# A change to a kernel

A Trainium2 kernel in raw Bass for eight cores. Each change is traced through the code before it is run; then its result is given, and at the end why.

## The inputs

From the reference program:

~~~python
D_MODEL = 2048
BATCH = 32
SEQ = 256
DEPTH = 1
DEC_BATCH = 8
DEC_SEQ = 1024
GRID_W = 64
D_MIX = D_MODEL
D_CHUNK = D_MIX // 2
D_SSM = D_MIX - D_CHUNK
CHUNK = 128
CHUNK_HEADS = 8
CHUNK_HEAD_DIM = D_CHUNK // CHUNK_HEADS
SSM_GROUP = 16
N_SSM_GROUPS = D_SSM // SSM_GROUP
SSM_STATE = 64
D_IN = 2 * D_CHUNK + D_SSM
D_FF = 4 * D_MODEL
N_MOD = 6
EPS = 1e-6
DT_MIN = 1e-3
DT_MAX = 1e-1
def setup_inputs(seed: int = 0) -> dict:
    key = jax.random.key(seed)
    ks = jax.random.split(key, 32)
    f32 = jnp.float32
    nrm = lambda k, shape, s: jax.random.normal(k, shape, f32) * s
    gain = lambda k, shape: 1.0 + 0.02 * jax.random.normal(k, shape, f32)
    lam_im_base = math.pi * jnp.arange(SSM_STATE, dtype=f32)
    return {
        "x_prompt": nrm(ks[0], (BATCH, SEQ, D_MODEL), 1.0),
        "x_sample": nrm(ks[1], (DEC_BATCH, DEC_SEQ, D_MODEL), 1.0),
        "state_ssm": nrm(ks[2], (DEC_BATCH, DEPTH, 2, 2, N_SSM_GROUPS, SSM_STATE), 0.3),
        "c": nrm(ks[3], (DEC_BATCH, D_MODEL), 1.0),
        "c_ctx": nrm(ks[4], (D_MODEL,), 1.0),
        "w_ada": nrm(ks[5], (DEPTH, D_MODEL, N_MOD * D_MODEL), 0.5 * D_MODEL ** -0.5),
        "b_ada": nrm(ks[6], (DEPTH, N_MOD * D_MODEL), 0.02),
        "g_pre_mix": gain(ks[7], (DEPTH, D_MODEL)),
        "w_in": nrm(ks[8], (DEPTH, D_MODEL, D_IN), D_MODEL ** -0.5),
        "chunk_w_s": nrm(ks[9], (DEPTH, CHUNK_HEADS, CHUNK, CHUNK), CHUNK ** -0.5),
        "chunk_b_s": gain(ks[10], (DEPTH, CHUNK_HEADS, CHUNK)),
        "chunk_g_v": gain(ks[11], (DEPTH, D_CHUNK)),
        "ssm_lam_re": -0.5 + 0.01 * jax.random.normal(ks[12], (DEPTH, 2, N_SSM_GROUPS, SSM_STATE), f32),
        "ssm_lam_im": lam_im_base + 0.01 * jax.random.normal(ks[13], (DEPTH, 2, N_SSM_GROUPS, SSM_STATE), f32),
        "ssm_log_dt": jax.random.uniform(ks[14], (DEPTH, 2, N_SSM_GROUPS), f32, math.log(DT_MIN), math.log(DT_MAX)),
        "ssm_b_re": nrm(ks[15], (DEPTH, 2, N_SSM_GROUPS, SSM_STATE, SSM_GROUP), (2 * SSM_GROUP) ** -0.5),
        "ssm_b_im": nrm(ks[16], (DEPTH, 2, N_SSM_GROUPS, SSM_STATE, SSM_GROUP), (2 * SSM_GROUP) ** -0.5),
        "ssm_c_re": nrm(ks[17], (DEPTH, 2, N_SSM_GROUPS, SSM_GROUP, SSM_STATE), 2.0 ** -0.5),
        "ssm_c_im": nrm(ks[18], (DEPTH, 2, N_SSM_GROUPS, SSM_GROUP, SSM_STATE), 2.0 ** -0.5),
        "ssm_d": nrm(ks[19], (DEPTH, D_SSM), 0.5),
        "w_glu": nrm(ks[20], (DEPTH, D_SSM, D_SSM), D_SSM ** -0.5),
        "b_glu": nrm(ks[21], (DEPTH, D_SSM), 0.02),
        "g_out_a": gain(ks[22], (DEPTH, D_CHUNK)),
        "g_out_b": gain(ks[23], (DEPTH, D_SSM)),
        "w_out": nrm(ks[24], (DEPTH, D_MIX, D_MODEL), D_MIX ** -0.5),
        "g_post_mix": gain(ks[25], (DEPTH, D_MODEL)),
        "g_pre_ffn": gain(ks[26], (DEPTH, D_MODEL)),
        "w_ff1": nrm(ks[27], (DEPTH, D_MODEL, D_FF), D_MODEL ** -0.5),
        "w_ff2": nrm(ks[28], (DEPTH, D_FF, D_MODEL), D_FF ** -0.5),
        "g_post_ffn": gain(ks[29], (DEPTH, D_MODEL)),
    }
~~~

## The kernel

This version passes the check below. Parts that the changes do not touch are left out, as marked.

~~~python
import contextlib
import math
import numpy as np
import concourse.bass as bass
import concourse.mybir as mybir
from concourse.bass_utils import run_bass_kernel_spmd
F32 = mybir.dt.float32
BF16 = mybir.dt.bfloat16
I32 = mybir.dt.int32
AF = mybir.ActivationFunctionType
ALU = mybir.AluOpType
AX = mybir.AxisListType
EPS = 1e-6
NCORES = 8
TWO_PI = 2.0 * math.pi
ENGINES = ("pe", "act", "dve", "pool", "sp")
class Count:
    def __init__(self, sem, known, step=1):
        self.sem, self.known, self.step, self.n, self.at = sem, known, step, 0, {}
    def inc(self, inst, name=None):
        self.n += self.step
        inst.then_inc(self.sem, self.step)
        if name is not None:
            self.at[name] = self.n
# ... lines 25 to 32 left out
def build():
# ... lines 34 to 71 left out
    PS = [st.enter_context(nc.psum_tensor("PS%d" % i, [128, 512], F32)) for i in range(8)]
    def words(a, n):
        return SB[:, a:a + n]
    A_HT, A_W, A_V, A_RING, A_WORK, A_MISC = 0, 16384, 24576, 32768, 36864, 50816
    taken = {}
    def carve(base, n):
        o = taken.get(base, 0)
        taken[base] = o + n
        return words(base + o, n)
# ... lines 81 to 85 left out
    ONESF = carve(A_MISC, 128)
    VEC = carve(A_MISC, 192)
    MODT = carve(A_MISC, 192).rearrange("p (k v) -> p k v", v=2)
    SCM = carve(A_MISC, 32).rearrange("p (k v) -> p k v", v=2)
    SCF = carve(A_MISC, 32).rearrange("p (k v) -> p k v", v=2)
    SCT = carve(A_MISC, 16).bitcast(BF16).rearrange("p (k v) -> p k v", v=2)
    EPSC = carve(A_MISC, 1)
    HPI = carve(A_MISC, 1)
    SMALL = carve(A_MISC, 240)
    BNS = words(A_MISC + taken[A_MISC], 192).rearrange("p (t a b) -> p t a b", t=8, a=4)
# ... lines 96 to 101 stand in the diff
    GPOST = VEC[:, 160:192].rearrange("p (w k) -> p w k", w=2)
    def smcol(i, n=1):
        return SMALL[:, i:i + n]
    HT = [words(A_HT + u * 8192, 8192).bitcast(BF16).rearrange("p (k n) -> p k n", k=16) for u in range(2)]
    WV = [words(A_W + j * 4096, 4096).bitcast(BF16).rearrange("p (k n) -> p k n", k=16) for j in range(2)]
    VH = words(A_V, 8192).bitcast(BF16).rearrange("p (u h n) -> p u h n", u=2, h=8)
    RINGV = [words(A_RING + i * 1024, 1024).bitcast(BF16).rearrange("p (k n) -> p k n", k=16) for i in range(4)]
    XS = [words((A_W if i < 4 else A_V) + (i % 4) * 2048, 2048) for i in range(8)]
# ... lines 110 to 116 left out
    taken[A_W] = 4096
    YT = [carve(A_W, 512) for _ in range(2)]
    SQA = carve(A_W, 512)
    ACCA = [carve(A_W, 512) for _ in range(4)]
# ... lines 121 to 128 left out
    QQ = [carve(A_WORK, 1024).bitcast(BF16).rearrange("p (d w n) -> p d w n", d=2, w=2) for _ in range(2)]
# ... lines 130 to 133 left out
    assert taken[A_WORK] <= A_MISC - A_WORK
    YG = [words(A_HT + u * 8192, 8192).rearrange("p (o n) -> p o n", o=8) for u in range(2)]
    YGB = [words(A_W + u * 4096, 4096).bitcast(BF16).rearrange("p (o n) -> p o n", o=8) for u in range(2)]
    WG = words(A_RING, 4096).bitcast(BF16).rearrange("p (k n) -> p k n", k=8)
    MTB = YGB
# ... lines 139 to 145 stand in the diff
    HTU = [[VH[:, u, h, :] for h in range(8)] + [MTB[u][:, o, :] for o in range(8)] for u in range(2)]
    WO = [words(a, 4096).bitcast(BF16).rearrange("p (k n) -> p k n", k=16)
          for a in (A_WORK, A_WORK + 4096, A_HT, A_HT + 4096)]
    MO = [words((A_HT if t < 4 else A_WORK) + (t % 4) * 2048, 2048) for t in range(8)]
    A_H1 = A_HT + 8192
    ATV = [words(A_H1, 2048).bitcast(BF16), words(A_H1 + 2048, 2048).bitcast(BF16)]
# ... lines 152 to 158 left out
    MIX = [RING2[1], ATV[1].bitcast(F32)]
# ... lines 160 to 208 left out
    for G in range(NG):
# ... lines 210 to 216 left out
    def C(name, step=1):
        if name not in counts:
            if name not in sems:
                sems[name] = st.enter_context(nc.semaphore(name))
            counts[name] = Count(sems[name], known.get(name, {}), step)
        return counts[name]
# ... lines 223 to 245 left out
    taken[A_WORK] = 0
# ... lines 247 to 265 left out
    def sp_start(e):
        ld = C("ld_c", 16)
        ld.inc(e.dma_start(out=C2T, in_=c2t_d))
        ld.inc(e.dma_start(out=LAM, in_=lam_d))
        ld.inc(e.dma_start(out=FREQ, in_=idx_d.partition_broadcast(128)))
        ld.inc(e.dma_start(out=PCOL, in_=pos_d))
        ld.inc(e.dma_start(out=IDF, in_=ident_d))
        ld.inc(e.dma_start(out=IDX, in_=idx_d[0:129].partition_broadcast(128)))
        ld.inc(e.dma_start(out=VEC, in_=vec_d))
        ld.inc(e.dma_start(out=RSEL, in_=rsel_d), "small")
        lg = C("ld_g", 16)
        lg.inc(e.dma_start(out=BRI.rearrange("p r g h -> p (r g h)"), in_=bri_d))
        lg.inc(e.dma_start(out=CRI.rearrange("p r g h -> p (r g h)"), in_=cri_d))
        lg.inc(e.dma_start(out=DDG.rearrange("p g a h -> p (g a h)"), in_=ddiag_d))
        lg.inc(e.dma_start(out=H0.rearrange("p g r -> p (g r)"), in_=h0_d), "all")
        for i in range(8):
            xload(e, i)
        dv, ac, pe_, po = C("s_dve"), C("s_act"), C("s_pe"), C("s_pool")
# ... lines 284 to 299 left out
        for gt in range(8):
            e.wait_ge(dv.sem, dv["cs", gt])
            e.wait_ge(po.sem, po["cs", gt])
# ... lines 303 to 314 left out
        ub.inc(e.dma_start(out=ub_d[0], in_=UBT.rearrange("p j u c -> p (j u c)")), 0)
# ... lines 316 to 319 left out
        dv = C("s_dve")
# ... lines 321 to 324 left out
    def piece(e, i):
        if i >= len(psrc):
            return
        _, src, k, old, _ = psrc[i]
# ... lines 329 to 343 left out
    def piece_ready(e, name):
        i = PIDX[name]
        k = psrc[i][2]
        ld = C("piece%d" % k, 16)
        e.wait_ge(ld.sem, ld[i])
        return RINGA[k] if name[0] == "ada" else RINGV[k]
    def ada_matmuls(e, n, out):
        wv = piece_ready(e, ("ada", n))
        for i in range(4):
            for kk in range(4):
                mm = e.matmul(out[:, 2 * i:2 * i + 2], lhsT=wv[:, kk, i * 128:(i + 1) * 128], rhs=SCT[:, (n % 4) * 4 + kk, :],
                              start=False, stop=(n % 4 == 3 and n not in range(31) and i == 3 and kk == 3))
        return mm
    def pool_start(e):
        done, dv, ac, ld = C("s_pool"), C("s_dve"), C("s_act"), C("ld_c", 16)
# ... lines 359 to 361 left out
        e.wait_ge(ld.sem, ld["small"])
# ... lines 363 to 414 left out
        cs, pe_ = C("st_cs%d" % (gt % 2), 16), C("s_pe")
# ... lines 416 to 429 left out
    def pe_start(e):
        done, ac, dv, po, ld, lg = C("s_pe"), C("s_act"), C("s_dve"), C("s_pool"), C("ld_c", 16), C("ld_g", 16)
# ... lines 432 to 438 left out
        def flip_b(gt):
            e.wait_ge(dv.sem, dv["bs", gt])
            e.wait_ge(po.sem, po["bs", gt])
# ... lines 442 to 449 left out
        def strips(gt):
            e.wait_ge(dv.sem, dv["cs", gt])
            e.wait_ge(po.sem, po["cs", gt])
# ... lines 453 to 463 left out
        def turn(q):
            for k in range(16):
# ... lines 466 to 471 left out
                else:
                    e.wait_ge(ac.sem, ac["ht", q if k >= 4 else q - 1, (k - 4) % 16])
# ... lines 474 to 502 left out
    def act_start(e):
        done, dv, pe_, ld = C("s_act"), C("s_dve"), C("s_pe"), C("ld_c", 16)
        e.wait_ge(ld.sem, ld["small"])
        done.inc(e.activation(out=SCT.rearrange("p k v -> p (k v)"), in_=C2T, func=AF.Silu), "sct")
        done.inc(e.activation(out=FREQ, in_=FREQ, func=AF.Exp, scale=-math.log(10000.0) / 512.0), "freq")
        done.inc(e.activation(out=G64[0], in_=LAM[:, 128:192], func=AF.Exp), "dt")
        e.wait_ge(dv.sem, dv["A"])
        done.inc(e.activation(out=G64[3], in_=G64[1], func=AF.Exp), "mag")
        done.inc(e.activation(out=RHO, in_=G64[1], func=AF.Exp, scale=8.0), "rho")
        e.wait_ge(dv.sem, dv["lamturn"])
        done.inc(e.activation(out=G64[5], in_=G64[4], func=AF.Sin, scale=-TWO_PI), "lamsin")
        done.inc(e.activation(out=G64[7], in_=G64[6], func=AF.Sin, scale=-TWO_PI, bias=HPI), "lamcos")
# ... lines 515 to 529 left out
        for c in range(16):
            e.wait_ge(dv.sem, dv["tturn", c])
            if c >= 2:
                tab, po = C("st_tab%d" % (c % 2), 16), C("s_pool")
                e.wait_ge(tab.sem, tab[c - 2])
                e.wait_ge(po.sem, po["tf", c - 2])
# ... lines 536 to 556 left out
        done, dv = C("s_act"), C("s_dve")
# ... lines 558 to 561 left out
        done.inc(e.activation(out=cb[:, :, :, 2, :], in_=cb[:, :, :, 0, :], func=AF.Copy, scale=-1.0), ("cs", gt))
    def squares(e, i):
        done, dv = C("s_act"), C("s_dve")
        if i < 8:
            e.wait_ge(dv.sem, dv["pos", i])
        else:
            ld = C("ld_xs%d" % (i % 8), 16)
            e.wait_ge(ld.sem, ld[i])
# ... lines 570 to 575 left out
        done, dv = C("s_act"), C("s_dve")
        e.wait_ge(dv.sem, dv["ms", q])
        done.inc(e.activation(out=smcol(48 + 4 * q, 4), in_=smcol(32 + 4 * q, 4), func=AF.Sqrt, bias=EPSC, scale=1.0 / 2048.0),
                 ("root", q))
    def turned(e, q, ks):
        done, pe_ = C("s_act"), C("s_pe")
# ... lines 582 to 594 left out
        done, ac, pe_, po, ld, lg = C("s_dve"), C("s_act"), C("s_pe"), C("s_pool"), C("ld_c", 16), C("ld_g", 16)
# ... lines 596 to 611 left out
        done.inc(e.tensor_copy(out=IDB, in_=IDF))
# ... lines 613 to 652 left out
        done.inc(e.tensor_tensor(out=DEN, in0=LR, in1=LR, op=ALU.mult))
        step(e.tensor_tensor(out=TM, in0=LI, in1=LI, op=ALU.mult))
        tt(DEN, DEN, TM, ALU.add)
        done.inc(e.reciprocal(out=INV, in_=DEN))
        step(e.tensor_scalar(out=NR, in0=LBR, scalar1=-1.0, scalar2=None, op0=ALU.add))
        done.inc(e.tensor_tensor(out=CRr, in0=NR, in1=LR, op=ALU.mult))
        step(e.tensor_tensor(out=TM, in0=LBI, in1=LI, op=ALU.mult))
        tt(CRr, CRr, TM, ALU.add)
        done.inc(e.tensor_tensor(out=CRr, in0=CRr, in1=INV, op=ALU.mult))
        done.inc(e.tensor_tensor(out=CIi, in0=LBI, in1=LR, op=ALU.mult))
# ... lines 663 to 727 left out
        done, pe_ = C("s_dve"), C("s_pe")
# ... lines 729 to 733 left out
        done.inc(e.tensor_copy(out=STRP[gt % 2], in_=pk))
        e.wait_ge(done.sem, done.n)
        done.inc(e.tensor_tensor(out=STRP[gt % 2][:, :, 112:128], in0=pk[:, :, 112:128], in1=DDG[:, gt, :, :], op=ALU.add), ("strip", gt))
    def start_rms(e, q, step):
        done, ac, pe_ = C("s_dve"), C("s_act"), C("s_pe")
        e.wait_ge(ac.sem, ac["sq", 4 * q + 3])
        ss = smcol(8 * q, 8).rearrange("p (t h) -> p t h", h=2)
        done.inc(e.tensor_tensor(out=smcol(32 + 4 * q, 4), in0=ss[:, :, 0], in1=ss[:, :, 1], op=ALU.add), ("ms", q))
        e.wait_ge(ac.sem, ac["root", q])
        step(e.reciprocal(out=smcol(64 + 4 * q, 4), in_=smcol(48 + 4 * q, 4)))
# ... lines 744 to 757 left out
    def sp_main(e):
        pe_, ac, dv = C("m_pe"), C("m_act"), C("m_dve")
        def rec1(P):
            if P >= 3:
                e.wait_ge(dv.sem, dv["q", 2 * P - 5])
                po = C("m_pool")
                e.wait_ge(po.sem, po["q", 2 * P - 6])
# ... lines 765 to 809 left out
        for t in range(LAG, SLOTS):
# ... lines 811 to 830 left out
            if t == 66:
                e.wait_ge(pe_.sem, pe_["U", 31])
                for k in range(2):
                    sy = C("st_y2_%d" % k, 16)
                    e.wait_ge(sy.sem, sy[24 + k])
# ... lines 836 to 840 left out
    def pool_main(e):
        done, dv, ac, pe_ = C("m_pool"), C("m_dve"), C("m_act"), C("m_pe")
        for t in range(LAG, SLOTS):
            s = t - LAG
            pool_pieces(e, t, t + 1)
            if s % 2 == 0:
                P = s // 2
# ... lines 848 to 859 left out
        done, dv, ac = C("m_pool"), C("m_dve"), C("m_act")
        e.wait_ge(dv.sem, dv["Z", r])
        e.wait_ge(ac.sem, ac["U", r])
        done.inc(e.tensor_tensor(out=YT[r % 2], in0=YT[r % 2], in1=UTMP[r % 2], op=ALU.mult), ("ya", r))
        if r >= 1:
            pool_acc(e, r - 1)
    def pool_acc(e, r):
        done, ac = C("m_pool"), C("m_act")
        e.wait_ge(ac.sem, ac["sqa", r])
        if r >= 4:
            e.wait_ge(done.sem, done.at.get(("acc", r - 4), done.n))
            done.inc(e.tensor_tensor(out=ACCA[r % 4], in0=ACCA[r % 4], in1=SQA, op=ALU.add), ("acc", r))
# ... lines 872 to 879 left out
    def pe_main(e, strips):
        done = C("m_pe")
# ... lines 882 to 888 left out
        def v(s):
            cb, i = divmod(s, 16)
            u, n = divmod(i, 8)
            if i == 0:
                ld = C("ld_wv%d" % cb, 16)
                e.wait_ge(ld.sem, ld["wv"])
            p = fill(e, ("v", s))
            for k in range(16):
                mm = e.matmul(p[:, :], lhsT=HT[u][:, k, n * 128:(n + 1) * 128], rhs=WV[cb][:, k, :], start=(k == 0), stop=(k == 15))
            done.inc(mm, ("v", s))
        def uu(r):
# ... lines 900 to 902 left out
            for k in range(16):
                mm = e.matmul(p[:, :], lhsT=wv[:, k, :], rhs=HT[u][:, k, hf * 512:(hf + 1) * 512], start=(k == 0), stop=(k == 15))
# ... lines 905 to 910 left out
            for n in range(4 * hf, 4 * hf + 4):
                mm = e.matmul(p[:, (n % 4) * 128:(n % 4 + 1) * 128], lhsT=VH[:, u, h, n * 128:(n + 1) * 128],
                              rhs=WSTR[(r // 2) % 2][:, n, :], start=True, stop=True)
            done.inc(mm, ("Z", r))
        def states(s):
# ... lines 916 to 922 left out
            for r in range(2):
                for g2 in range(2):
                    mm = e.matmul(PS[4 + s % 2][64 * g2:64 * g2 + 64, r * 256:(r + 1) * 256],
# ... lines 926 to 928 left out
        def out(P):
            gt = P // 4
            dv, po, ac = C("m_dve"), C("m_pool"), C("m_act")
# ... lines 932 to 934 left out
            e.wait_ge(po.sem, po["q", 2 * P])
# ... lines 936 to 944 left out
            for n, (d, w, ri) in enumerate(terms):
                cw = {(0, 0): 0, (0, 1): 1, (1, 0): 1, (1, 1): 2}[w, ri]
                for g2 in range(2):
                    rows_ = slice(64 * g2, 64 * g2 + 64)
                    mm = e.matmul(PS[6 + g2][:, o:o + 256], lhsT=ct[d][rows_, cw, :], rhs=QQ[P % 2][rows_, d, w, ri * 256:(ri + 1) * 256],
# ... lines 950 to 962 left out
        ht, bt = C("s_act"), C("s_act")
        e.wait_ge(ht.sem, ht["ht", 3, 15])
# ... lines 965 to 985 left out
    def act_main(e):
        done, pe_, dv, po = C("m_act"), C("m_pe"), C("m_dve"), C("m_pool")
# ... lines 988 to 1004 left out
        def uu(r):
            if r >= 2:
                e.wait_ge(po.sem, po["ya", r - 2])
            e.wait_ge(pe_.sem, pe_["U", r])
            done.inc(e.activation(out=UTMP[r % 2], in_=bank(("U", r))[:, :], func=AF.Copy), ("U", r))
        def ya(r):
            h, (u, hf) = r // 4, divmod(r % 4, 2)
            e.wait_ge(po.sem, po["ya", r])
            done.inc(e.activation(out=VH[:, u, h, hf * 512:(hf + 1) * 512], in_=YT[r % 2], func=AF.Copy, scale=GOA[:, h:h + 1]),
                     ("mt", r))
            if r >= 5:
                e.wait_ge(po.sem, po["acc", r - 1])
# ... lines 1017 to 1023 left out
        def gelu(P):
            e.wait_ge(pe_.sem, pe_["y", P])
            if P >= 2:
                sy = C("st_y2_%d" % (P % 2), 16)
                e.wait_ge(sy.sem, sy[P - 2])
# ... lines 1029 to 1063 left out
    def dve_main(e):
        done, pe_, ac, po = C("m_dve"), C("m_pe"), C("m_act"), C("m_pool")
# ... lines 1066 to 1068 left out
        def q(s):
            if s % 2:
                P = s // 2
                if P >= 2:
                    e.wait_ge(pe_.sem, pe_["y", P - 2])
                e.wait_ge(done.sem, done.at["scan", s])
                for w in range(2):
                    done.inc(e.tensor_tensor(out=q_view(s, w), in0=s_view(s), in1=tab(s, w, 0), op=ALU.mult), ("q", s))
            else:
                e.wait_ge(done.sem, done.at["scan", s])
            fin = SST[s % 2].rearrange("p (r u t c) -> p r u t c", r=2, u=2, t=4)[:, :, 1, :, 32]
            done.inc(e.tensor_copy(out=FSR.rearrange("p (g r t) -> p g r t", g=64, r=2)[:, s, :, :], in_=fin), ("fs", s))
        def step(s):
# ... lines 1082 to 1087 left out
            if s:
                e.wait_ge(done.sem, done.at["scan", s - 1])
# ... lines 1090 to 1095 left out
            e.wait_ge(done.sem, done.at["p", s])
# ... lines 1097 to 1100 left out
            if s >= 2 and s % 2 == 0:
                e.wait_ge(po.sem, po["q", s - 2])
# ... lines 1103 to 1148 left out
    def sp_glu(e):
        dv, po = C("glu_dve"), C("glu_pool")
        for k in range(2):
            sy = C("st_y2_%d" % k, 16)
            e.wait_ge(sy.sem, sy.n)
        for u in range(2):
            yg_load(e, u, 3)
            if u == 0:
                e.wait_ge(dv.sem, dv["grow"])
                C("st_rows", 16).inc(e.dma_start(out=rows_d.rearrange("w v (k q) -> (w v k) q", q=128), in_=GROW), "rows")
                e.wait_ge(po.sem, po["ns"])
# ... lines 1160 to 1163 left out
    def pool_glu(e):
        done, ac = C("glu_pool"), C("glu_act")
# ... lines 1166 to 1171 left out
        for k in range(2):
            sy = C("st_y2_%d" % k, 16)
            e.wait_ge(sy.sem, sy[30 + k])
# ... lines 1175 to 1178 left out
        for q in range(4):
            yg = C("ld_yg%d" % (4 + q), 16)
            e.wait_ge(yg.sem, yg["yg"])
        for j in range(2):
# ... lines 1183 to 1189 stand in the diff
    def glu_acc(e, i):
        done, ac = C("glu_pool"), C("glu_act")
        a = (i // 16) * 2 + i % 2
        if i % 16 >= 2:
            e.wait_ge(ac.sem, ac["sqb", i])
            if i % 16 >= 4:
                e.wait_ge(done.sem, done.at["acc", i - 2])
# ... lines 1197 to 1204 stand in the diff
        done.inc(mm, "ra")
        e.wait_ge(dv.sem, dv["gcol"])
        done.inc(e.transpose(out=PS[1][0:64, 0:128], in_=GCOL, identity=IDF), "grow")
        wg = C("ld_wg", 16)
        e.wait_ge(wg.sem, wg["wg"])
        for i in range(32):
# ... lines 1211 to 1215 left out
            if i >= 4:
                e.wait_ge(ac.sem, ac["sig", i - 4])
            elif i == 0:
                e.wait_ge(ac.sem, ac["rr"])
            elif i == 1:
                e.wait_ge(dv.sem, dv["grow"])
            for k in range(8):
                mm = e.matmul(PS[i % 4][:, :], lhsT=WG[:, k, o * 128:(o + 1) * 128], rhs=YGB[u][:, k, th * 512:(th + 1) * 512],
                              start=(k == 0), stop=(k == 7))
            done.inc(mm, ("glu", i))
# ... lines 1226 to 1249 stand in the diff
            done.inc(e.activation(out=YGB[0][:, o, :], in_=YG[0][:, o, :], func=AF.Copy), ("cast", 0, o))
        for i in range(33):
            if i < 32:
                e.wait_ge(pe_.sem, pe_["glu", i])
                if i >= 2:
                    e.wait_ge(dv.sem, dv["yg", i - 2])
                if i == 0:
                    rows, ns = C("st_rows", 16), C("glu_pool")
                    e.wait_ge(rows.sem, rows["rows"])
                    e.wait_ge(ns.sem, ns["ns"])
                done.inc(e.activation(out=SIGT[i % 2], in_=PS[i % 4][:, :], func=AF.Sigmoid, bias=BGL[:, i % 16 // 2:i % 16 // 2 + 1],
# ... lines 1261 to 1270 stand in the diff
        a = 2 * u + th
        e.wait_ge(dv.sem, dv["yg", i])
        if o and i >= 4:
            j = i - 2 if (i - 2) % 16 >= 2 else i - 4 if (i - 4) >= 0 else None
            if j is not None and (j % 16) >= 2:
                e.wait_ge(po.sem, po["acc", j])
        if i == 16:
# ... lines 1278 to 1293 stand in the diff
    def dve_glu(e):
        done, ac, pe_ = C("glu_dve"), C("glu_act"), C("glu_pe")
        for w in range(2):
# ... lines 1297 to 1299 left out
        done.inc(e.scalar_tensor_tensor(out=SCF, in0=MODT[:, 64:80, :], scalar=1.0, in1=GPF.unsqueeze(2).to_broadcast([128, 16, 2]),
                                        op0=ALU.add, op1=ALU.mult), "scf")
        e.wait_ge(ac.sem, ac["rr"])
        done.inc(e.reciprocal(out=RA, in_=smcol(0, 16)), "RA")
        e.wait_ge(pe_.sem, pe_["grow"])
        done.inc(e.tensor_copy(out=GROW, in_=PS[1][0:64, 0:128]), "grow")
        for o in range(0, 8, 2):
            glu_cast(e, 0, o)
        for i in range(32):
# ... lines 1309 to 1318 stand in the diff
        e.wait_ge(yg.sem, yg["yg"])
        if u == 1 and o == 0:
            e.wait_ge(pe_.sem, pe_["ra"])
        done.inc(e.tensor_copy(out=YGB[u][:, o, :], in_=YG[u][:, o, :]), ("cast", u, o))
    def glu_gate(e, i):
        done, ac = C("glu_dve"), C("glu_act")
        u, (o, th) = i // 16, divmod(i % 16, 2)
        ysl = YG[u][:, o, th * 512:(th + 1) * 512]
        e.wait_ge(ac.sem, ac["sig", i])
        if u == 0 and i == 0:
            e.wait_ge(ac.sem, ac["cast", 0, 7])
# ... lines 1330 to 1354 stand in the diff
        e.wait_ge(done.sem, done.n)
        done.inc(e.scalar_tensor_tensor(out=smcol(col + 2), in0=smcol(col), scalar=smcol(col), in1=smcol(col + 1),
                                        op0=ALU.mult, op1=ALU.add), name)
    def act_root(e, done, col, name):
        done.inc(e.activation(out=smcol(col + 3), in_=smcol(col + 2), func=AF.Sqrt, bias=EPSC[:, 0:1], scale=1.0), name)
# ... lines 1360 to 1364 left out
        (kind, G, h), src = fsrc[p]
# ... lines 1366 to 1377 left out
    def ff_ready(e, name):
        p = FIDX[name]
        ld = C("ffp_%d" % (p % 3), 16)
        e.wait_ge(ld.sem, ld[p])
# ... lines 1382 to 1384 left out
    def sp_back(e):
        dv, ac, po, pe_ = C("back_dve"), C("back_act"), C("back_pool"), C("back_pe")
        gp, ga = C("glu_pe"), C("glu_act")
        e.wait_ge(gp.sem, gp["glu", 31])
        for i in range(16):
            u, t = i // 8, i % 8
            ld, sty = C("ld_x_%d" % (i % 2), 16), C("st_y_%d" % (i % 2), 16)
            if i >= 2:
                e.wait_ge(sty.sem, sty["res", i - 2])
                e.wait_ge(ac.sem, ac["xn", i - 2])
            ld.inc(e.dma_start(out=XT[i % 2][:, :], in_=xrows(xpos_d if u == 0 else x_in[1], t)), ("res", i))
            if i == 0:
                e.wait_ge(ga.sem, ga["mt", 1, 7])
# ... lines 1398 to 1402 left out
        for n in range(2):
            if n == 0:
                sty = C("st_y_1", 16)
                e.wait_ge(sty.sem, sty["res", 15])
# ... lines 1407 to 1411 left out
            for t in range(8):
                if t < 2:
                    sty = C("st_y_%d" % (t % 2), 16)
                    e.wait_ge(sty.sem, sty["res", 14 + t] if n == 0 else sty["fin", 0, 6 + t])
# ... lines 1416 to 1429 left out
    def keep_x1(e, i):
        po, sty = C("back_pool"), C("st_y_%d" % (i % 2), 16)
        e.wait_ge(po.sem, po["x1", i])
        sty.inc(e.dma_start(out=xrows(y_out[i // 8], i % 8), in_=XT[i % 2][:, :]), ("res", i))
    def load_x1(e, n, t):
        C("ld_x_%d" % (t % 2), 16).inc(e.dma_start(out=XF[t % 2][:, :], in_=xrows(y_out[n], t)), ("fin", n, t))
    def store_y(e, n, t):
        po, sty = C("ffn_pool"), C("st_y_%d" % (t % 2), 16)
        e.wait_ge(po.sem, po["y", n, t])
        sty.inc(e.dma_start(out=xrows(y_out[n], t), in_=XF[t % 2][:, :]), ("fin", n, t))
    def pool_back(e):
        dv, done = C("back_dve"), C("back_pool")
        ga = C("glu_act")
        e.wait_ge(ga.sem, ga["mt", 1, 7])
        ff_load(e, 0)
        ff_load(e, 1)
        for i in range(16):
            ld = C("ld_x_%d" % (i % 2), 16)
            e.wait_ge(ld.sem, ld["res", i])
# ... lines 1449 to 1457 left out
            pool_fin(e, 1, t)
    def pool_fin(e, n, t):
        done, dv, ld = C("ffn_pool"), C("ffn_dve"), C("ld_x_%d" % (t % 2), 16)
# ... lines 1461 to 1507 stand in the diff
            if G + 1 < NG:
                pe_ff1(e, G + 1)
            pe_ff2(e, G)
    def pe_ff1(e, G):
        done, ac, res = C("ff1_pe"), C("ffn_act"), C("back_act")
# ... lines 1513 to 1520 stand in the diff
                wv = ff_ready(e, ("ff1", G, i // 4))
# ... lines 1522 to 1529 stand in the diff
            done.inc(mm, (G, i))
            if i % 4 == 3:
                done.at["last", G, i // 4] = done.n
# ... lines 1533 to 1536 left out
    def pe_ff2(e, G):
        done, ac, dv = C("ff2_pe"), C("ffn_act"), C("ffn_dve")
        e.wait_ge(dv.sem, dv["sq", G, 7])
        for n, (t, nb) in enumerate(ff2_order(G)):
            wv = ff_ready(e, ("ff2", G, nb // 2))
            if G * 32 + n >= 4:
                pg, pn = divmod(G * 32 + n - 4, 32)
# ... lines 1544 to 1550 stand in the diff
                              rhs=wv[:, cc, (nb % 2) * 512:(nb % 2 + 1) * 512], start=(cc == 0), stop=(cc == 3))
            done.inc(mm, (G, n))
            if G % 16 != 15 and n == 15:
                done.at["last", G, 0] = done.n
        done.at["last", G, 0] = done.at.get(("last", G, 0), done.n)
        done.at["last", G, 1] = done.n
    def act_back(e):
# ... lines 1558 to 1573 stand in the diff
            act_root(e, done, c1, ("root", i))
            e.wait_ge(dv.sem, dv["rstd", i])
            done.inc(e.activation(out=MIX[i % 2], in_=XT[i % 2][:, :], func=AF.Copy, scale=smcol(c1 + 4)), ("xn", i))
        for i in range(17):
# ... lines 1578 to 1589 left out
                if i < 16:
                    evict(i, 2)
                    evict(i, 3)
            if i < 16:
# ... lines 1594 to 1602 stand in the diff
            if G % 16 == 0:
                f, p2, fd = C("ffn_act"), C("ff2_pe"), C("ffn_dve")
                for n, (t, nb) in enumerate(ff2_order(G)):
                    if G == 16 and nb == 0:
# ... lines 1607 to 1615 left out
    def back_ht(e, i, groups, done, pe_):
        u, t = i // 8, i % 8
        for kg in groups:
            e.wait_ge(pe_.sem, pe_["tr", i, kg])
# ... lines 1620 to 1626 stand in the diff
                    done.inc(e.tensor_scalar(out=dst, in0=src, scalar1=SCF[:, k, u:u + 1], scalar2=MODT[:, 48 + k, u:u + 1],
                                             op0=ALU.mult, op1=ALU.add), ("ht", i, kg))
    def act_ff1(e, G):
        done, p1, dv = C("ffn_act"), C("ff1_pe"), C("ffn_dve")
# ... lines 1631 to 1637 left out
    def act_fin(e, n, tiles):
        done, dv = C("ffn_act"), C("ffn_dve")
        for t in tiles:
            e.wait_ge(dv.sem, dv["ms", n, t])
# ... lines 1642 to 1656 stand in the diff
                e.wait_ge(done.sem, done.n)
                if t == 0:
                    gm = C("ld_gm%d" % (i // 8), 16)
                    e.wait_ge(gm.sem, gm["all"])
# ... lines 1661 to 1667 stand in the diff
                for c4 in range(4):
                    done.inc(e.bn_stats(out=BNS[:, t, c4, :], in_=XT[i % 2][:, c4 * 512:(c4 + 1) * 512]))
                dve_stat(e, done, BNS[:, t, :, :].rearrange("p a b -> p (a b)"), 4, c1, ("ms", i))
# ... lines 1671 to 1677 stand in the diff
            if G == 16:
                for i in range(8):
                    dve_sq(e, 17, (i,))
# ... lines 1681 to 1684 left out
    def dve_sq(e, G, ii):
        done, ac, p2 = C("ffn_dve"), C("ffn_act"), C("ff2_pe")
        for i in ii:
            cc, th = divmod(i, 2)
# ... lines 1689 to 1693 left out
    def dve_sums(e, G):
        done, ac, p2 = C("ffn_dve"), C("ffn_act"), C("ff2_pe")
# ... lines 1696 to 1698 left out
        for n, (t, nb) in enumerate(ff2_order(G)):
            fsl = MO[t][:, nb * 512:(nb + 1) * 512]
            e.wait_ge(p2.sem, p2[G, n])
            if G % 16 >= 2:
                e.wait_ge(done.sem, done.at["f", G - 1, ff2_order(G - 1).index((t, nb))])
# ... lines 1704 to 1713 left out
        done = C("ffn_dve")
# ... lines 1715 to 1719 left out
        done, ac, gf = C("ffn_dve"), C("ffn_act"), C("ld_gf", 16)
# ... lines 1721 to 1724 left out
        done.inc(e.reciprocal(out=smcol(col + 4), in_=smcol(col + 3)))
        e.wait_ge(done.sem, done.n)
        done.inc(e.scalar_tensor_tensor(out=MO[t], in0=MO[t], scalar=smcol(col + 4), in1=GF[:, :], op0=ALU.mult,
                                        op1=ALU.mult), ("fin", n, t))
# ... lines 1729 to 1831 left out
def kernel(**inputs):
# ... lines 1833 to 1836 left out
    res = run_bass_kernel_spmd(nc, maps, core_ids=list(range(NCORES)))
# ... lines 1838 to 1842 left out
~~~

## The check

Each version is built for the chip and then run in the instruction-level simulator with its race detector on. The run must end, and the outputs must be finite and agree with the reference within bounds. A version can fail by a data race, a semaphore race, a deadlock, NaN or inf, wrong values, a read of memory that it has not written, or a refusal by the build. The simulator fills memory that was never written with NaN and refuses most reads of bytes that still belong to an earlier tile.

## Change 1, to the kernel above

~~~diff
--- before.py
+++ after.py
@@ -96,6 +96,7 @@
     RHO = carve(A_MISC, 64)
     H0 = carve(A_MISC, 128).rearrange("p (g r) -> p g r", r=2)
     RA = carve(A_MISC, 16)
+    RB = carve(A_MISC, 16)
     assert A_MISC + taken[A_MISC] <= 53200
     BADA, GPM, GPF, GOA, GOB, BGL, GVD = (VEC[:, 0:96], VEC[:, 96:112], VEC[:, 112:128], VEC[:, 128:136], VEC[:, 136:144],
                                           VEC[:, 144:152], VEC[:, 152:160])
@@ -139,7 +140,7 @@
     A_TAIL = A_WORK + 8192
     SIGT = [carve(A_TAIL, 512) for _ in range(2)]
     SQB = [carve(A_TAIL, 512) for _ in range(2)]
-    MAE = [carve(A_TAIL, 1024) for _ in range(2)]
+    taken[A_TAIL] += 2048
     ACCB = [carve(A_TAIL, 512) for _ in range(4)]
     NST, GROW, GCOL = SIGT[0][:, 0:256], SIGT[0][0:64, 256:384], SIGT[0][:, 384:448]
     NSB = ACCB[2]
@@ -1183,7 +1184,7 @@
             wo_load(e, j)
         for i in range(32):
             glu_acc(e, i)
-            if i == 27:
+            if i == 18:
                 e.wait_ge(ac.sem, ac["mt", 0, 7])
                 for j in (2, 3):
                     wo_load(e, j)
@@ -1197,8 +1198,6 @@
             done.inc(e.tensor_tensor(out=ACCB[a], in0=ACCB[a], in1=SQB[i % 2], op=ALU.add), ("acc", i))
     def pe_glu(e):
         done, ac, dv = C("glu_pe"), C("glu_act"), C("glu_dve")
-        for a in range(4):
-            done.inc(e.matmul(PS[4 + a][:, :], lhsT=ONESF, rhs=ACCA[a], start=True, stop=True), ("ma", a))
         for i in range(16):
             mm = e.matmul(PS[0][:, i:i + 1], lhsT=ACCA[i // 4][:, (i % 4) * 128:(i % 4 + 1) * 128], rhs=ONESF[:, 0:1], start=True,
                           stop=True)
@@ -1226,24 +1225,18 @@
             if i == 16:
                 glu_total(e, 0)
     def glu_total(e, u):
-        done, ac, po = C("glu_pe"), C("glu_act"), C("glu_pool")
+        done, po = C("glu_pe"), C("glu_pool")
         for th in range(2):
-            e.wait_ge(ac.sem, ac["mae", 2 * u + th])
             e.wait_ge(po.sem, po["acc", 16 * u + 14 + th])
-            done.inc(e.matmul(PS[4 + 2 * u + th][:, :], lhsT=ONESF, rhs=ACCB[2 * u + th], start=True, stop=True), ("mb", u, th))
+            acc = ACCB[2 * u + th].rearrange("p (j n c) -> p n j c", j=4, n=8)
+            for t in range(8):
+                mm = e.matmul(PS[4 + u][64 * th:64 * th + 64, t:t + 1], lhsT=acc[:, t, :, :], rhs=ONESF[:, 0:1], start=True, stop=True,
+                              tile_position=(0, 64 * th))
+        done.inc(mm, ("mb", u))
     def act_glu(e):
         done, pe_, dv, po = C("glu_act"), C("glu_pe"), C("glu_dve"), C("glu_pool")
         e.wait_ge(pe_.sem, pe_["ra"])
         done.inc(e.activation(out=smcol(0, 16), in_=PS[0][:, 0:16], func=AF.Sqrt, bias=EPSC, scale=1.0 / 1024.0), "rr")
-        for k in range(2):
-            sy = C("st_y2_%d" % k, 16)
-            e.wait_ge(sy.sem, sy[30 + k])
-        for a in range(4):
-            u, hf = divmod(a, 2)
-            e.wait_ge(pe_.sem, pe_["ma", a])
-            done.inc(e.activation(out=MAE[u].rearrange("p (j n c) -> p n j c", j=8, n=8)[:, 4 * hf:4 * hf + 4, :, :],
-                                  in_=PS[4 + a][:, :].rearrange("p (n j c) -> p n j c", n=4, j=8), func=AF.Identity, bias=EPSC,
-                                  scale=1.0 / 1024.0), ("mae", a))
         for o in range(1, 8, 2):
             yg = C("ld_yg%d" % (o // 2), 16)
             e.wait_ge(yg.sem, yg["yg"])
@@ -1261,10 +1254,11 @@
                                       scale=1.0), ("sig", i))
             if i >= 1:
                 glu_square(e, i - 1)
-            if i == 18:
-                glu_ratio_act(e, 0)
-            if 19 <= i < 27:
-                glu_mt(e, 0, i - 19)
+            if 16 <= i < 20:
+                glu_mt(e, 0, 2 * i - 32)
+                glu_mt(e, 0, 2 * i - 31)
+            if i == 20:
+                glu_root(e, 0)
     def glu_square(e, i):
         done, dv, po = C("glu_act"), C("glu_dve"), C("glu_pool")
         u, (o, th) = i // 16, divmod(i % 16, 2)
@@ -1278,16 +1272,15 @@
             ns = C("st_ns", 16)
             e.wait_ge(ns.sem, ns["ns"])
         done.inc(e.activation(out=SQB[i % 2] if o else ACCB[a], in_=YG[u][:, o, th * 512:(th + 1) * 512], func=AF.Square), ("sqb", i))
-    def glu_ratio_act(e, u):
-        done, dv = C("glu_act"), C("glu_dve")
-        for th in range(2):
-            e.wait_ge(dv.sem, dv["quot", u, th])
-            done.inc(e.activation(out=ACCB[2 * u + th], in_=ACCB[2 * u + th], func=AF.Sqrt), ("ratio", u, th))
+    def glu_root(e, u):
+        done, pe_ = C("glu_act"), C("glu_pe")
+        e.wait_ge(pe_.sem, pe_["mb", u])
+        done.inc(e.activation(out=smcol(16 + 8 * u, 8), in_=PS[4 + u][:, 0:8], func=AF.Sqrt, bias=EPSC, scale=1.0 / 1024.0), ("rb", u))
     def glu_mt(e, u, o):
         done, dv, pe_ = C("glu_act"), C("glu_dve"), C("glu_pe")
         if o == 0:
             e.wait_ge(pe_.sem, pe_["glu", 16 * u + 15])
-        e.wait_ge(dv.sem, dv["rat", u, o])
+        e.wait_ge(dv.sem, dv["yg", 16 * u + 2 * o + 1])
         done.inc(e.activation(out=MTB[u][:, o, :].rearrange("p (n j c) -> p j n c", n=8, j=8),
                               in_=YG[u][:, o, :].rearrange("p (j n c) -> p j n c", j=8, n=8), func=AF.Copy, scale=GOB[:, o:o + 1]),
                  ("mt", u, o))
@@ -1309,10 +1302,8 @@
             glu_gate(e, i)
             if 1 <= i < 9:
                 glu_cast(e, 1, i - 1)
-            if i == 17:
-                glu_quot(e, 0)
-            if 18 <= i < 26:
-                glu_rat(e, 0, i - 18)
+            if i == 22:
+                glu_recip(e, 0)
     def glu_cast(e, u, o):
         done, pe_ = C("glu_dve"), C("glu_pe")
         yg = C("ld_yg%d" % (u * 4 + o // 2), 16)
@@ -1330,25 +1321,10 @@
         if i == 16:
             e.wait_ge(done.sem, done.at["cast", 1, 7])
         done.inc(e.tensor_tensor(out=ysl, in0=ysl, in1=SIGT[i % 2], op=ALU.mult), ("yg", i))
-    def glu_quot(e, u):
-        done, pe_ = C("glu_dve"), C("glu_pe")
-        for th in range(2):
-            a = 2 * u + th
-            e.wait_ge(pe_.sem, pe_["mb", u, th])
-            done.inc(e.tensor_scalar(out=ACCB[a], in0=PS[4 + a][:, :], scalar1=1.0 / 1024.0, scalar2=EPS, op0=ALU.mult, op1=ALU.add),
-                     ("mbe", u, th))
-            e.wait_ge(done.sem, done.n)
-            done.inc(e.reciprocal(out=ACCB[a], in_=ACCB[a]))
-            e.wait_ge(done.sem, done.n)
-            done.inc(e.tensor_tensor(out=ACCB[a], in0=ACCB[a], in1=MAE[u][:, th * 512:(th + 1) * 512], op=ALU.mult), ("quot", u, th))
-    def glu_rat(e, u, o):
+    def glu_recip(e, u):
         done, ac = C("glu_dve"), C("glu_act")
-        for th in range(2):
-            i = 16 * u + 2 * o + th
-            ysl = YG[u][:, o, th * 512:(th + 1) * 512]
-            e.wait_ge(ac.sem, ac["ratio", u, th])
-            e.wait_ge(ac.sem, ac["sqb", i])
-            done.inc(e.tensor_tensor(out=ysl, in0=ysl, in1=ACCB[2 * u + th], op=ALU.mult), ("rat", u, o))
+        e.wait_ge(ac.sem, ac["rb", u])
+        done.inc(e.reciprocal(out=RB[:, 8 * u:8 * u + 8], in_=smcol(16 + 8 * u, 8)), ("RB", u))
     def dve_stat(e, done, stats, nst, col, name):
         e.wait_ge(done.sem, done.n)
         done.inc(e.bn_aggr(out=smcol(col, 2), in_=stats))
@@ -1461,47 +1437,47 @@
         e.wait_ge(ld.sem, ld["fin", n, t])
         e.wait_ge(dv.sem, dv["fin", n, t])
         done.inc(e.tensor_tensor(out=XF[t % 2][:, :], in0=XF[t % 2][:, :], in1=MO[t], op=ALU.add), ("y", n, t))
+    order = [(0, 0), (0, 1), (1, 0), (1, 1), (0, 2), (0, 3), (1, 2), (1, 3)] + [(i, nb) for i in range(2, 16) for nb in range(4)]
+    def mix_bank(i, nb):
+        return 2 * (order.index((i, nb)) % 2)
     def pe_back(e):
         done, ac, dv = C("back_pe"), C("back_act"), C("back_dve")
-        def project(i, nbs):
+        def project(i, nb):
             u, t = i // 8, i % 8
-            for nb in nbs:
-                if t == 0:
-                    mt = C("glu_act")
-                    e.wait_ge(mt.sem, mt["mt", u, 7])
-                if i == 0:
-                    ld, ga = C("ld_wo_%d" % nb, 16), C("glu_act")
-                    e.wait_ge(ld.sem, ld["wo"])
-                    e.wait_ge(ga.sem, ga["sig", 28 + nb])
-                else:
-                    e.wait_ge(ac.sem, ac["mix", i - 1, nb])
-                for k in range(16):
-                    mm = e.matmul(PS[nb][:, :], lhsT=HTU[u][k][:, t * 128:(t + 1) * 128], rhs=WO[nb][:, k, :], start=(k == 0),
-                                  stop=(k == 15))
-                done.inc(mm, ("mix", i, nb))
-                if (i, nb) == (0, 1):
-                    glu_total(e, 1)
+            n = order.index((i, nb))
+            if t == 0:
+                mt = C("glu_act")
+                e.wait_ge(mt.sem, mt["mt", u, 7])
+            if i == 0:
+                ld = C("ld_wo_%d" % nb, 16)
+                e.wait_ge(ld.sem, ld["wo"])
+            if n < 2:
+                ga = C("glu_act")
+                e.wait_ge(ga.sem, ga["sig", 29 + 2 * n])
+            else:
+                e.wait_ge(ac.sem, ac[("mix",) + order[n - 2]])
+                e.wait_ge(dv.sem, dv[("mix",) + order[n - 2]])
+            for k in range(16):
+                mm = e.matmul(PS[2 * (n % 2) + k // 8][:, :], lhsT=HTU[u][k][:, t * 128:(t + 1) * 128], rhs=WO[nb][:, k, :],
+                              start=(k % 8 == 0), stop=(k % 8 == 7))
+            done.inc(mm, ("mix", i, nb))
+            if (i, nb) == (0, 1):
+                glu_total(e, 1)
         def flip(i):
             e.wait_ge(ac.sem, ac["xn", i])
             for kg in range(4):
                 if i >= 1:
-                    by = dv if kg % 2 else ac
+                    by = dv if kg == 1 else ac
                     e.wait_ge(by.sem, by["ht", i - 1, kg])
-                elif kg >= 2:
-                    gd = C("glu_dve")
-                    e.wait_ge(gd.sem, gd["mbe", 1, kg - 2])
                 for j in range(4):
                     k = kg * 4 + j
                     tr = e.transpose(out=PS[4 + kg][:, j * 128:(j + 1) * 128], in_=MIX[i % 2][:, k * 128:(k + 1) * 128],
                                      identity=IDF[:, :])
                 done.inc(tr, ("tr", i, kg))
-        for nbs in ((0, 1), (2, 3)):
-            project(0, nbs)
-            project(1, nbs)
-        flip(0)
-        for i in range(2, 16):
-            project(i, range(4))
-            flip(i - 1)
+        for i, nb in order:
+            project(i, nb)
+            if nb == 3 and i >= 1:
+                flip(i - 1)
         pe_ff1(e, 0)
         flip(15)
         for G in range(NG):
@@ -1513,8 +1489,8 @@
         u = G // 16
         if G in (0, 16):
             rd = C("back_dve")
-            e.wait_ge(rd.sem, rd["ht", 7 if G == 0 else 15, 3])
-            e.wait_ge(res.sem, res["ht", 7 if G == 0 else 15, 2])
+            e.wait_ge(rd.sem, rd["ht", 7 if G == 0 else 15, 1])
+            e.wait_ge(res.sem, res["ht", 7 if G == 0 else 15, 3])
         for i in range(8):
             cc, th = divmod(i, 2)
             if i % 4 == 0:
@@ -1522,8 +1498,11 @@
             if G * 8 + i >= 4:
                 pg, pi = divmod(G * 8 + i - 4, 8)
                 e.wait_ge(ac.sem, ac["relu", pg, pi])
+            elif i % 2:
+                e.wait_ge(res.sem, res["mix", 15, 2 + i // 2])
             else:
-                e.wait_ge(res.sem, res["mix", 15, i])
+                rd = C("back_dve")
+                e.wait_ge(rd.sem, rd["mix", 15, 2 + i // 2])
             for k in range(16):
                 mm = e.matmul(PS[(G * 8 + i) % 4][:, :], lhsT=wv[:, k, (cc % 2) * 128:(cc % 2 + 1) * 128],
                               rhs=HTU[u][k][:, th * 512:(th + 1) * 512], start=(k == 0), stop=(k == 15))
@@ -1544,7 +1523,7 @@
                 by = ac if pg % 16 == 0 else dv
                 e.wait_ge(by.sem, by["f", pg, pn])
             else:
-                res = C("back_dve") if n % 2 else C("back_act")
+                res = C("back_dve") if n == 1 else C("back_act")
                 e.wait_ge(res.sem, res["ht", 15, n])
             for cc in range(4):
                 mm = e.matmul(PS[4 + n % 4][:, :], lhsT=AT[G % 2][:, cc, t * 128:(t + 1) * 128],
@@ -1558,16 +1537,19 @@
         done, dv, pe_ = C("back_act"), C("back_dve"), C("back_pe")
         def evict(i, nb):
             if i == 1 and nb == 0:
-                glu_ratio_act(e, 1)
+                glu_root(e, 1)
                 for o in range(8):
                     glu_mt(e, 1, o)
                 ga = C("glu_act")
                 e.wait_ge(ga.sem, ga["mt", 1, 7])
             if nb == 0 and i >= 2:
                 e.wait_ge(pe_.sem, pe_["tr", i - 2, 3])
+            if i % 8 == 0 and nb == 0:
+                gd = C("glu_dve")
+                e.wait_ge(gd.sem, gd["RB", i // 8])
             e.wait_ge(pe_.sem, pe_["mix", i, nb])
-            done.inc(e.activation(out=MIX[i % 2][:, nb * 512:(nb + 1) * 512], in_=PS[nb][:, :], func=AF.Copy,
-                                  scale=RA[:, i:i + 1]), ("mix", i, nb))
+            done.inc(e.activation(out=MIX[i % 2][:, nb * 512:(nb + 1) * 512], in_=PS[mix_bank(i, nb) + 1][:, :], func=AF.Copy,
+                                  scale=RB[:, i:i + 1]), ("mix", i, nb))
         def normed(i):
             c1 = 144 + (i % 8) * 8
             e.wait_ge(dv.sem, dv["ms", i])
@@ -1594,9 +1576,9 @@
                 e.wait_ge(dv.sem, dv["ms0", i])
                 act_root(e, done, 80 + (i % 8) * 8, ("root0", i))
             if 1 <= i < 16:
-                back_ht(e, i - 1, (0, 2), done, pe_)
+                back_ht(e, i - 1, (0, 2, 3), done, pe_)
         act_ff1(e, 0)
-        back_ht(e, 15, (0, 2), done, pe_)
+        back_ht(e, 15, (0, 2, 3), done, pe_)
         for G in range(NG):
             if G + 1 < NG:
                 act_ff1(e, G + 1)
@@ -1620,7 +1602,7 @@
             for j in range(4):
                 k = kg * 4 + j
                 dst, src = HTU[u][k][:, t * 128:(t + 1) * 128], PS[4 + kg][:, j * 128:(j + 1) * 128]
-                if kg % 2 == 0:
+                if kg != 1:
                     done.inc(e.activation(out=dst, in_=src, func=AF.Identity, scale=SCF[:, k, u:u + 1],
                                           bias=MODT[:, 48 + k, u:u + 1]), ("ht", i, kg))
                 else:
@@ -1642,15 +1624,27 @@
             act_root(e, done, 16 + t * 8, ("root", n, t))
     def dve_back(e):
         done, ac, pe_ = C("back_dve"), C("back_act"), C("back_pe")
-        glu_quot(e, 1)
-        for o in range(8):
-            glu_rat(e, 1, o)
+        def mix(i, nb):
+            sl = MIX[i % 2][:, nb * 512:(nb + 1) * 512]
+            e.wait_ge(ac.sem, ac["mix", i, nb])
+            done.inc(e.scalar_tensor_tensor(out=sl, in0=PS[mix_bank(i, nb)][:, :], scalar=RA[:, i:i + 1], in1=sl, op0=ALU.mult,
+                                            op1=ALU.add), ("mix", i, nb))
+        def mix_stat(i, nb):
+            e.wait_ge(done.sem, done.at["mix", i, nb])
+            done.inc(e.bn_stats(out=BNS[:, i % 8, nb, :], in_=MIX[i % 2][:, nb * 512:(nb + 1) * 512]))
+        for n, nb in ((0, 0), (0, 1), (1, 0), (1, 1)):
+            mix(n, nb)
+            if (n, nb) == (0, 1):
+                glu_recip(e, 1)
         for i in range(17):
             if i < 16:
                 t, c0, c1 = i % 8, 80 + (i % 8) * 8, 144 + (i % 8) * 8
                 for nb in range(4):
-                    e.wait_ge(ac.sem, ac["mix", i, nb])
-                    done.inc(e.bn_stats(out=BNS[:, t, nb, :], in_=MIX[i % 2][:, nb * 512:(nb + 1) * 512]))
+                    if i >= 2 or nb >= 2:
+                        mix(i, nb)
+                    if nb % 2:
+                        mix_stat(i, nb - 1)
+                        mix_stat(i, nb)
                 dve_stat(e, done, BNS[:, t, :, :].rearrange("p a b -> p (a b)"), 4, c0, ("ms0", i))
                 e.wait_ge(ac.sem, ac["root0", i])
                 done.inc(e.reciprocal(out=smcol(c0 + 4), in_=smcol(c0 + 3)))
@@ -1661,7 +1655,7 @@
                 done.inc(e.scalar_tensor_tensor(out=MIX[i % 2], in0=MIX[i % 2], scalar=smcol(c0 + 4), in1=GM[i // 8],
                                                 op0=ALU.mult, op1=ALU.mult), ("mg", i))
             if 1 <= i < 16:
-                back_ht(e, i - 1, (1, 3), done, pe_)
+                back_ht(e, i - 1, (1,), done, pe_)
             if i < 16:
                 po = C("back_pool")
                 e.wait_ge(po.sem, po["x1", i])
@@ -1671,7 +1665,7 @@
                 e.wait_ge(ac.sem, ac["root", i])
                 done.inc(e.reciprocal(out=smcol(c1 + 4), in_=smcol(c1 + 3)), ("rstd", i))
         dve_sq(e, 0, range(8))
-        back_ht(e, 15, (1, 3), done, pe_)
+        back_ht(e, 15, (1,), done, pe_)
         for G in range(NG):
             if G + 1 < NG and G != 16:
                 dve_sq(e, G + 1, range(8))
~~~

### Trace

1. The hunks, in order.
 - RB, 16 words, is carved at A_MISC before `assert A_MISC + taken[A_MISC] <= 53200`.
 - MAE becomes a 2048-word gap; ACCB keeps its address.
 - `wo_load` of j=2,3 moves from i==27 to i==18 in pool_glu.
 - The "ma" matmuls (PS[4..7]) go. glu_total writes columns 0..7 of PS[4+u], with column tiles of 64 output rows.
 - act_glu loses the st_y2 waits and mae; glu_mt runs at i=16..19, glu_root at 20.
 - glu_quot and glu_rat become glu_recip (DVE, i==22 for u=0).
 - pe_back projects into bank pairs (0,1) and (2,3); ACT evicts the odd bank with RB, DVE adds the even bank with RA.
 - back_ht groups move: ACT 0,2,3; DVE 1. pe_ff1 and pe_ff2 waits follow.

2. Space. A_MISC is 50816, so the limit leaves 2384 words. Printed carves: ONESF 128, VEC 192, MODT 192, SCM 32, SCF 32, SCT 16, EPSC 1, HPI 1, SMALL 240, RHO 64, H0 128, RA 16: 1042, with RB 1058. BNS is at `words(A_MISC + taken[A_MISC], 192)`, taken at that point. In the strip 96..101 only the shown lines stand: RHO, H0, RA follow BNS at the same offset, so BNS aliases RHO 64 + H0 128 = 192 words exactly. RA starts right after BNS, RB after RA. So RA and RB lie outside BNS. RB survives.

3. Does smcol(16+8u, 8) collide? For u=0, cols 16..23; for u=1, 24..31. RA's source is smcol(0,16). dve_stat in back uses 80 and up. act_root with 16+t*8 is in the FFN, later. Closed.

4. glu_total operands. `acc[:, t, :, :]` from "p (j n c) -> p n j c", j=4, n=8, so c=16: lhsT is [128, 4, 16], 64 columns, output rows 64*th..+64. Which positions? Position within u is j*128+n*16+c with j over 8 (th gives j//4). glu_mt stores "p (n j c)" with n outer, so tile t=n, row j*16+c; j=4*th+j', row 64*th+16*j'+c. Matches. The tile position (0, 64*th) fits a start partition of 64. fp32 sums of squares against ONESF[:,0:1] give column sums in [64,1]. RB[row, t] matches row and tile t.

5. PSUM flags. Each matmul has start=True on a fresh column; a later start clears bits only, not data, as the Trainium skill's PSUM page states, and no matmul accumulates. Data remains. Bank sharing: th=0 and th=1 are column tiles of one row tile; permitted. PS[4], PS[5] previous users: earlier "ma" matmuls are removed; what other earlier phase wrote and read PS[4], PS[5]? In main, states use PS[4 + s%2], drained by DVE's `step`; out uses PS[6+g2]. At glu_total(0), PE waits on acc 14/15, which depends on sqb, yg, sig and all casts, after yg loads of y2 stores; the last states reads precede the last y. DVE runs dve_glu after dve_main, and yg values are counted in glu_dve. A wait on po acc follows ac sqb following dv yg. The order is transitive. Closed.

6. Removed waits: "mae" waited for st_y2 30,31 on ACT. MAE overlapped old storage; SIGT and SQB in A_TAIL = A_WORK+8192 too. Does ACT's sigmoid write SIGT onto QQ or Y2 staging? It waits on `rows` and `glu_pe` glu 0; SP in sp_glu waits `sy.sem, sy.n` for both k before yg_load, and the rows store comes after those waits. i==0 waits rows. Before that, act_glu's casts write YGB[0] in A_W after ld_yg, whose last quarter (`yg_load(e, u, 3)`) follows the same SP waits. Closed. PE's first glu no longer has "ma"; PS[0] "ra" is as before, and ACCA waits for "ra" are in left-out lines or ahead. The removed "ma" loop was the first in pe_glu, and waits before ACCA reads are not printed within it; the loop printed contains no wait and the "def" line is followed directly by it. So the "ra" matmuls at once read ACCA, as "ma" did: no wait is printed between pe_main's end and ACCA. The pre-change first matmul had the same need, so the order must come from the left-out lines. PS[0] writes were in the same place with regard to act.

7. YGB[0] cast on u=1: glu_cast(1,0) waits "ra", which guards ACCA in A_W. After the change "ra" is still past all ACCA reads: the ma reads are gone. Closed.

8. glu_mt(0,o) at i=16..19 writes MTB[0]=YGB[0], read by glu matmuls 0..15; o==0 waits glu 15. It waits dv yg 2o+1, and yg 2o is earlier on the same engine. YG[0] is read by squares on the same ACT. Order: at i=16, sig 16 is issued, then glu_square(15), then mt 0,1. No wait on PE glu ahead of i. DVE yg 15 needs only sig 15. Closed.

9. wo_load j=2,3 at pool i==18, after glu_acc(18), waits mt(0,7), at ACT i=19. These load WO[2], WO[3] into A_HT..+8192 = YG[0]. Readers of YG[0]: squares to 15 (before mt 7), mt 0..7, gates 0..15, casts. Rat removed. Deadlock? Pool acc 18 (i%16=2) waits sqb 18, issued at ACT i=19 before glu_mt(6),(7). ACT sqb at i=17..19 needs po acc j: glu_square(18) is o=1, j=16, 16%16=0, none. After pool's wait, ACT's later steps need acc 18 and so on, past the mt. ACT reaches mt 7 after sig 19 and sqb 18, needing yg 18, no pool. Closed.

10. glu_root(0) at ACT i=20 waits mb 0; PE's glu_total(0) at i=16 waits acc 14, 15 in pool; pool reaches those before 18. Glu PE 16 needs sig 12. Closed. glu_recip at DVE i==22 waits rb 0, issued in ACT i=20 after sig 20, before sig 21. DVE glu_gate(22) precedes it: it needs sig 22, later. No cycle. Sqrt on smcol with bias EPSC `[128,1]`: legal, and PS[4] all 128 rows, 8 columns, were written.

11. Accuracy of ACCB: sqb at o==0 writes ACCB[a] for u=1, a=2,3; at i==16 it waits ns, since NSB=ACCB[2]. Unchanged. ACCB[0] not overwritten now. SQB reuse stays.

12. pe_back banks. order n=0 (0,0): banks 0,1; n=1 (0,1): banks 2,3. Waits: n=0 sig 29; n=1 sig 31. Bank 0 last held glu 28, bank 1 glu 29; sig in order, so 29 covers both; 31 covers 2 and 3. mt(u=0,7) waits for HTU[0]. Then glu_total(1) waits acc 30,31: pool acc 31 waits sqb 31, made at ACT i=32. Closed. n=2 (1,0) waits ACT mix(0,0) and DVE mix(0,0). ACT evict order: evict(0,0), presumably (0,1), then evict(1,0) which starts with glu_root(1), waiting mb 1, issued after (0,1). Left-out lines 1578.. hold the sequence: the printed tail is evict(i,2), evict(i,3) with the first parts unprinted; the diff shows evict(1,0) following. If the unprinted lines issue evict 0,1 of i=0 and i=1 before (0,2), the ACT order equals `order`; the DVE start list (0,0),(0,1),(1,0),(1,1) agrees.

13. RB for u=0 wait: i=0,nb=0 waits glu_dve RB 0. RB 1 at i==8: DVE glu_recip(1) comes after mix(0,1), waits rb 1, from ACT evict(1,0) head, needing mb 1. DVE mix(1,0) follows. ACT evict(1,0) waits mix(1,0), PE n=2, needing DVE mix(0,0). No cycle. glu_root(1) writes smcol 24..31; its name is in glu_act. Which Count does glu_recip(1) wait on? glu_act. Good. Does smcol or RB 8..15 clash with BNS? Step 2 says not.

14. MIX write: MIX[0]=RING2[1], old WG in A_RING? evict(0,0) waits pe mix(0,0), after all glu in the PE queue. MIX[1]=ATV[1] lies at A_H1+2048 = A_HT+10240, inside YG[1]. evict(1,0) waits mt(1,7), after which YG[1] is dead: DVE gates to 31 precede, and squares to 31 too. Before, rat did the same. The XT load at i=0 follows the wait on glu 31, and the wait on mt(1,7) stands behind it; unchanged.

15. In-place DVE: mix waits ac mix, reads PS even bank and MIX sl; one PSUM input, RA pointer. Collision: ACT reads bank odd, DVE even: different. PE rewrites after both. evict(i>=2, nb 0) overwrites MIX[i%2] after tr(i-2,3): later than xn, by which DVE reads are past. Does the "mg" line wait on mixes? dve_stat waits done.n, covers all. mix_stat waits mix. Middle trip i=5: mix(5,0), mix(5,1), stats, mix(5,2)... PE (5,2) needs mixes (5,0). Closed. PE order (0,2),(0,3),(1,2),(1,3): DVE at i=0 takes mix(0,2),(0,3), then stats, root0, mg, rstd; i=1 takes (1,2). PE (1,2) needs mix (0,2) only. flip(0) now comes after (1,3), not before (2,*): same place. At i=1, DVE waits x1/ms chain of i=0 depending on tr(0)? x1 depends on MIX mg, pool; `xn` precedes flip. ACT's evict(1,2) for i=1 precedes back_ht. DVE at the end of i=0 waits ac root(0): ACT normed(0) position: loop of 17, in left-out lines 1578-1589. If normed(0) occurs in trip i=1 after evict(1,2),(1,3), then evict(1,3) needs PE (1,3), needing mix(0,3)... n=7 needs n=5 (0,3): done. If evict(2,0),(2,1) come before normed, PE (2,0) n=8 needs DVE mix(1,2), n=6, which DVE issues only in trip 1 after rstd(0), needing ACT root(0). 
    The printed tail of that loop, with `evict(i, 2)` nested at a deeper level and root0 after it, does not show normed's place. What the printed lines require is normed(i-1) ahead of evict(i,2): PE (i,2) needs DVE mix(i,0), which follows rstd(i-1). Nothing printed contradicts that; the place is left out.

16. flip(0) dropped the "mbe" waits. PS[5], read by glu_root(1), is followed by xn 0, which comes after ms 0 from DVE, after glu_recip(1), after rb 1. Ordered. PS[6], PS[7] now carry no "mb". Kg waits: kg 1 by DVE, others by ACT; back_ht's `kg != 1` matches.

17. FFN waits. (15,2) has order index 62, banks 0 and 1; (15,3) banks 2 and 3. pe_ff1 i=0 waits DVE (15,2), i=1 ACT (15,2), i=2 DVE (15,3), i=3 ACT (15,3): each the reader of that bank. pe_ff2 n=1 waits DVE, 0, 2, 3 ACT. Correct.

18. RA read by DVE without its own wait: mix waits ac mix, and that ACT instruction follows a wait on glu_dve RB 0, a later count than RA. Ordered. Algebra: k 0..7 (VH half) lands in the even bank scaled RA, k 8..15 in the odd scaled RB, both 1/rms; the ratio is no longer needed.

19. Forecast: no fault found. The riskiest access is the DVE read-modify-write of MIX beside the two-bank reuse; the waits on `ac[("mix",) + order[n - 2]]` and `dv[("mix",) + order[n - 2]]` close the bank reuse, and DVE's wait on `ac["mix", i, nb]` puts the read-modify-write behind ACT. What remains open is the left-out ACT loop head. A pass is expected.

Verdict before the run: it passes the check (chance of passing: 80 in 100).

### Result

The version was refused by the build.

~~~text
AssertionError: matmul: the stationary operand (lhsT) lowers to [[53200, 128], [128, 4], [1, 16]], which must be a [K, M] pattern with exactly one free dimension (got 3 dims including the partition dim); slice or rearrange lhsT so its free dims merge (the compiler back end: "RHS AP can only have one free dimension")
  line 1762, in build: block.tensor(prog_pe)
  line 1727, in prog_pe: pe_glu(e)
  line 1226, in pe_glu: glu_total(e, 0)
  line 1233, in glu_total: mm = e.matmul(PS[4 + u][64 * th:64 * th + 64, t:t + 1], lhsT=acc[:, t, :, :], rhs=ONESF[:, 0:1], start=True, stop=True,
~~~

## Trying a fix

The message says that `lhsT=acc[:, t, :, :]` lowers to [[53200, 128], [128, 4], [1, 16]]: 128 partitions, then 4 runs of 16 words, each run 128 words after the last. A stationary operand may have one free dimension, and these two do not merge, because 128 is not 16. Change 1 set this off with the `"p (j n c) -> p n j c"` view in `glu_total`; step 4 checked only its order. The repair here is to make the 64 columns of tile t one run, still in the order 16*j+c. Splitting the matmul by j would put outputs at partition offsets of 16, which are no column tile. `glu_square` writes every addend of ACCB, directly for o == 0 and through SQB otherwise, so storing its output as (n, j, c) serves both; `glu_acc` adds word by word. The transposes and the other printed matmuls whose operands the change touches have one free dimension.

~~~diff
--- before.py
+++ after.py
@@ -1229,8 +1229,7 @@
         for th in range(2):
             e.wait_ge(po.sem, po["acc", 16 * u + 14 + th])
-            acc = ACCB[2 * u + th].rearrange("p (j n c) -> p n j c", j=4, n=8)
             for t in range(8):
-                mm = e.matmul(PS[4 + u][64 * th:64 * th + 64, t:t + 1], lhsT=acc[:, t, :, :], rhs=ONESF[:, 0:1], start=True, stop=True,
-                              tile_position=(0, 64 * th))
+                mm = e.matmul(PS[4 + u][64 * th:64 * th + 64, t:t + 1], lhsT=ACCB[2 * u + th][:, 64 * t:64 * t + 64],
+                              rhs=ONESF[:, 0:1], start=True, stop=True, tile_position=(0, 64 * th))
         done.inc(mm, ("mb", u))
     def act_glu(e):
@@ -1272,5 +1271,8 @@
             ns = C("st_ns", 16)
             e.wait_ge(ns.sem, ns["ns"])
-        done.inc(e.activation(out=SQB[i % 2] if o else ACCB[a], in_=YG[u][:, o, th * 512:(th + 1) * 512], func=AF.Square), ("sqb", i))
+        dst = SQB[i % 2] if o else ACCB[a]
+        done.inc(e.activation(out=dst.rearrange("p (n j c) -> p j n c", n=8, j=4),
+                              in_=YG[u][:, o, th * 512:(th + 1) * 512].rearrange("p (j n c) -> p j n c", j=4, n=8),
+                              func=AF.Square), ("sqb", i))
     def glu_root(e, u):
         done, pe_ = C("glu_act"), C("glu_pe")
~~~

Word 64*t+16*j+c of ACCB now holds the square sum for tile t and row 64*th+16*j+c, so each `lhsT` is one run of 64 words. The activation's views have the form that `glu_mt` already uses, and every instruction covers the same 512 words, so no count, wait or space total changes. The build stopped early, so a later refusal, or a deadlock or race resting on the unprinted ACT loop head, may still show. Chance of passing: 77 in 100.

The patched version passed the check.

The pass confirms the relaid ACCB, and a deadlock or race that the forecast left open did not show; the patched version was not run on a chip. The patch cures the fault and gives up no wait, overlap or part of the change. "Step 4 checked only its order" is false: it also checked output rows and tile position. "every instruction covers the same 512 words" holds for the squares; each matmul reads 64.

## Why change 1 failed

The rule that decides the case is the message's: a stationary operand is a [K, M] pattern with one free dim, so without DoubleRow a view with several free dims passes only if they merge into one. Before the change `glu_total` had ONESF as lhsT and ACCB as `rhs`, so the layout of ACCB never met this rule. The change swapped the two roles.

On a chip. The build refuses this version, so no program exists and nothing reaches a chip.

The trace in hindsight. Step 4 went wrong. It wrote out the operand as "lhsT is [128, 4, 16], 64 columns" and checked which position each column stands for, the output rows and the tile position. It assumed that a pattern with two free dims is a legal stationary operand. The removed matmuls used `lhsT=ONESF`, and the kept one takes `ACCA[i // 4][:, (i % 4) * 128:(i % 4 + 1) * 128]`: each lhsT is one contiguous run.

Step 2 holds: its printed carves total 1042 words and 1058 with RB, and the build got past the size assert. RHO follows the BNS line directly, so BNS covers exactly RHO and H0.

Step 7 names the wrong tile: for u=1 `glu_cast` writes `YGB[1]`, not YGB[0]. Its argument about ACCA stands, since YGB[1] is the half of A_W that holds ACCA.

Step 12 says that the diff shows evict(1,0) following. The diff shows only the branch inside `evict` for that case; the calls are in left-out lines.

Step 9 has a false detail. For `glu_square(18)`, `(i - 2) % 16` is 0, so j falls to `i - 4`, which is 14, and ACT does wait on the pool's acc 14. The pool issues acc 14 before it reaches i==18, so there is still no cycle.

Step 15 says that `flip(0)` comes "not before (2,\*)". It runs after (1,3) and before (2,0), as it did before the change, so "same place" is the true part. Its rule that normed(i-1) must come ahead of evict(i,2) holds only from i=2 on: DVE issues mix(1,0) before its loop, so for i=1 it does not follow rstd(0).

The deadlock that step 15 could not rule out from the unprinted ACT loop head did not show in the run of the patched version.

When a change passes a rearranged view as the lhsT of a matmul without DoubleRow, write the view as steps and counts and check that its free dims merge into one; if they do not, the builder refuses it.
